# Rescheduling of the attention phase: a new event timetable, with the softmax join split into two events

A Trainium2 kernel in Tile, reviewed for correctness before it was run.

## The reference

~~~python
import math
import jax, jax.numpy as jnp
from jax import lax
import numpy as np
D_MODEL = 1024
BATCH = 1
SEQ = 256
DEPTH = 2
N_A = DEPTH // 2
N_B = DEPTH - N_A
N_DENSE = (DEPTH + 1) // 2
N_MOE = DEPTH // 2
CONV_WIDTH = 3
HEAD_DIM = 64
N_HEADS = D_MODEL // (2 * HEAD_DIM)
V_DIM = 2 * HEAD_DIM
D_FF = 256 * ((8 * D_MODEL // 3 + 255) // 256)
N_EXPERTS = 8
TOP_K = 2
D_FF_EXPERT = 7 * D_MODEL // 2
Q_BLOCK = 128
EPS = 1e-6
kernel_name = "yoco_shortconv_diffattn_moe"
def rmsnorm(x, g):
    xf = x.astype(jnp.float32)
    y = xf * lax.rsqrt(jnp.mean(xf * xf, axis=-1, keepdims=True) + EPS)
    return (y * g.astype(jnp.float32)).astype(x.dtype)
def lambda_init(layer_idx_1based):
    return 0.8 - 0.6 * math.exp(-0.3 * (layer_idx_1based - 1))
def swiglu(h, w_gu, w_down):
    gu = h @ w_gu
    g, u = jnp.split(gu, 2, axis=-1)
    return (jax.nn.silu(g) * u) @ w_down
def short_conv_mixer(h, w_in, conv_w, w_out):
    S = h.shape[1]
    bcv = h @ w_in
    b, c, v = jnp.split(bcv, 3, axis=-1)
    u = c * v
    up = jnp.pad(u, ((0, 0), (CONV_WIDTH - 1, 0), (0, 0)))
    z = up[:, 0:S] * conv_w[0]
    for j in range(1, CONV_WIDTH):
        z = z + up[:, j:j + S] * conv_w[j]
    return (b * z) @ w_out
def shared_kv(stream, ln_kv, w_kv, k_norm):
    Bsz, S, _ = stream.shape
    h = rmsnorm(stream, ln_kv)
    kv = h @ w_kv
    k = kv[..., :2 * N_HEADS * HEAD_DIM].reshape(Bsz, S, N_HEADS, 2, HEAD_DIM)
    k = rmsnorm(k, k_norm)
    v = kv[..., 2 * N_HEADS * HEAD_DIM:].reshape(Bsz, S, N_HEADS, V_DIM)
    return k, v
def diff_attention(h, k, v, w_q, q_norm, lam_params, sub_norm, w_o, lam_init):
    Bsz, S, _ = h.shape
    scale = HEAD_DIM ** -0.5
    q = (h @ w_q).reshape(Bsz, S, N_HEADS, 2, HEAD_DIM)
    q = rmsnorm(q, q_norm) * scale
    lp = lam_params.astype(jnp.float32)
    lam = (jnp.exp(jnp.sum(lp[0] * lp[1])) - jnp.exp(jnp.sum(lp[2] * lp[3])) + lam_init)
    n_blk = S // Q_BLOCK
    qb = q.reshape(Bsz, n_blk, Q_BLOCK, N_HEADS, 2, HEAD_DIM).transpose(1, 0, 2, 3, 4, 5)
    kpos = jnp.arange(S)
    def block(args):
        qi, bi = args
        s = jnp.einsum('bqhcd,bkhcd->bhcqk', qi, k).astype(jnp.float32)
        qpos = bi * Q_BLOCK + jnp.arange(Q_BLOCK)
        mask = kpos[None, :] <= qpos[:, None]
        s = jnp.where(mask, s, -jnp.inf)
        p = jax.nn.softmax(s, axis=-1)
        a = p[:, :, 0] - lam * p[:, :, 1]
        return jnp.einsum('bhqk,bkhe->bqhe', a.astype(v.dtype), v)
    o = lax.map(block, (qb, jnp.arange(n_blk)))
    o = o.transpose(1, 0, 2, 3, 4).reshape(Bsz, S, N_HEADS, V_DIM)
    o = rmsnorm(o, sub_norm) * (1.0 - lam_init)
    return o.reshape(Bsz, S, N_HEADS * V_DIM) @ w_o
def moe_swiglu(h, w_router, w_gu_e, w_down_e):
    logits = (h @ w_router).astype(jnp.float32)
    top_v, top_i = lax.top_k(logits, TOP_K)
    gates = jax.nn.softmax(top_v, axis=-1)
    combine = jnp.sum(jax.nn.one_hot(top_i, N_EXPERTS, dtype=jnp.float32) * gates[..., None], axis=-2)
    combine = combine.astype(h.dtype)
    out = jnp.zeros_like(h)
    for e in range(N_EXPERTS):
        out = out + combine[..., e:e + 1] * swiglu(h, w_gu_e[e], w_down_e[e])
    return out
def setup_inputs(seed: int = 0) -> dict:
    key = jax.random.key(seed)
    ks = jax.random.split(key, 24)
    D = D_MODEL
    f32 = jnp.float32
    def nrm(k, shape, scale):
        return jax.random.normal(k, shape, f32) * scale
    def gain(k, shape):
        return 1.0 + 0.02 * jax.random.normal(k, shape, f32)
    kv_width = 2 * N_HEADS * HEAD_DIM + N_HEADS * V_DIM
    return {
        "x": jax.random.normal(ks[0], (BATCH, SEQ, D), f32),
        "ln_mix": gain(ks[1], (DEPTH, D)),
        "ln_ffn": gain(ks[2], (DEPTH, D)),
        "conv_w_in": nrm(ks[3], (N_A, D, 3 * D), D ** -0.5),
        "conv_w": nrm(ks[4], (N_A, CONV_WIDTH, D), CONV_WIDTH ** -0.5),
        "conv_w_out": nrm(ks[5], (N_A, D, D), D ** -0.5),
        "ln_kv": gain(ks[6], (D,)),
        "w_kv": nrm(ks[7], (D, kv_width), D ** -0.5),
        "k_norm": gain(ks[8], (HEAD_DIM,)),
        "attn_w_q": nrm(ks[9], (N_B, D, 2 * N_HEADS * HEAD_DIM), D ** -0.5),
        "q_norm": gain(ks[10], (N_B, HEAD_DIM)),
        "lam_params": nrm(ks[11], (N_B, 4, HEAD_DIM), 0.1),
        "sub_norm": gain(ks[12], (N_B, V_DIM)),
        "attn_w_o": nrm(ks[13], (N_B, N_HEADS * V_DIM, D), (N_HEADS * V_DIM) ** -0.5),
        "ffn_w_gu": nrm(ks[14], (N_DENSE, D, 2 * D_FF), D ** -0.5),
        "ffn_w_down": nrm(ks[15], (N_DENSE, D_FF, D), D_FF ** -0.5),
        "router_w": nrm(ks[16], (N_MOE, D, N_EXPERTS), D ** -0.5),
        "moe_w_gu": nrm(ks[17], (N_MOE, N_EXPERTS, D, 2 * D_FF_EXPERT), D ** -0.5),
        "moe_w_down": nrm(ks[18], (N_MOE, N_EXPERTS, D_FF_EXPERT, D), D_FF_EXPERT ** -0.5),
    }
def reference(x, ln_mix, ln_ffn, conv_w_in, conv_w, conv_w_out, ln_kv, w_kv, k_norm,
              attn_w_q, q_norm, lam_params, sub_norm, attn_w_o, ffn_w_gu, ffn_w_down,
              router_w, moe_w_gu, moe_w_down):
    k_sh = None
    v_sh = None
    for i in range(DEPTH):
        h = rmsnorm(x, ln_mix[i])
        if i < N_A:
            x = x + short_conv_mixer(h, conv_w_in[i], conv_w[i], conv_w_out[i])
        else:
            j = i - N_A
            x = x + diff_attention(h, k_sh, v_sh, attn_w_q[j], q_norm[j], lam_params[j],
                                   sub_norm[j], attn_w_o[j], lambda_init(i + 1))
        h = rmsnorm(x, ln_ffn[i])
        if i % 2 == 0:
            x = x + swiglu(h, ffn_w_gu[i // 2], ffn_w_down[i // 2])
        else:
            x = x + moe_swiglu(h, router_w[i // 2], moe_w_gu[i // 2], moe_w_down[i // 2])
        if i == N_A - 1:
            k_sh, v_sh = shared_kv(x, ln_kv, w_kv, k_norm)
    return x
_drawn_inputs = setup_inputs
def setup_inputs(seed=0):
    import zlib
    import numpy as np
    out = dict(_drawn_inputs(seed))
    spreads = {}
    factors = {'ln_kv': 2.851, 'k_norm': 4.676, 'q_norm': 2.86, 'sub_norm': 3.72}
    for name, (base, spread) in spreads.items():
        noise = np.random.default_rng([zlib.crc32(name.encode()), seed]).standard_normal(out[name].shape)
        drawn = base * np.exp(spread * noise) if base else spread * noise
        out[name] = __import__('jax').numpy.asarray(drawn.astype(out[name].dtype))
    for name, factor in factors.items():
        out[name] = (out[name] * factor).astype(out[name].dtype)
    return out
~~~

## The kernel before

This version passed the check below.

Parts that the change does not touch are left out, as marked.

~~~python
import math
from contextlib import ExitStack
from functools import partial
import concourse.bass as bass
import concourse.tile as tile
from concourse import mybir
from concourse._compat import with_exitstack
from concourse.masks import make_identity
F32 = mybir.dt.float32
F32R = mybir.dt.float32r
I32 = mybir.dt.int32
AF = mybir.ActivationFunctionType
ALU = mybir.AluOpType
AX = mybir.AxisListType
PSUM = bass.MemoryType.PSUM
P = 128
EPS = 1e-6
NEG = -1e30
CUTS = [(0, 512), (512, 512)]
SPLIT, RAW, ROOMS, PAIRS = 4, 5, 7, 5
ORDER = "YYYBBXXXBBXXBYYSSSSXHH"
WARM, N_WARM = 14, (0, 1, 1)
GROUP, GROUPS, AT_ONCE = 32, 3, 2
AT_FIRST = 6
SLOTS = GROUP * GROUPS
TURNS = [0, 5, 1, 2, 6, 3, 4, 7]
LIGHT = 5
CONV = [6, 7, 10, 13]
ATTENTION = [
    0, 4, 7, 15, 9, 19.01, 21.01, 27.01, 26, 26.01, 27, 32.01, 32, 34, 39, 41, 42, 44, 49, 46, 46.01, 54, 55, 75.03,
    68, 40, 53.02, 52, 70, 56, 63.01, 56.01, 64, 66.02, 72.01, 71, 75.02, 75.04, 75.05, 75.06, 76, 81.02, 86, 90.01,
    89, 98, 72, 81.01, 92.01, 100, 76.01, 83, 82.01, 93, 92, 98.01, 96.01, 103, 103.01, 105.01, 105, 118, 10, 10.01,
    11, 17.01, 17, 19, 20, 21, 27.02, 31, 27.03, 31.02, 31.01, 33, 37, 37.01, 41.01, 41.02, 48, 48.02, 48.01, 48.03,
    53, 53.01, 61, 63, 63.02, 63.03, 64.01, 66.01, 66, 67, 75, 75.01, 78, 79, 79.01, 81, 82, 83.01, 89.01, 90, 94,
    94.01, 94.02, 94.03, 95, 96, 105.02, 111, 111.01, 111.03, 111.02, 111.04, 114, 114.01]
ROUTE = [
    121, 124, 122, 124.01, 122.01, 125, 124.02, 125.01, 124.03, 128.0, 125.03, 128.05, 127, 128.06, 128.02, 128.1,
    128.11, 125.02, 128.01, 128.03, 128.3, 128.31, 128.12, 128.13, 128.17, 128.18, 128.32, 128.33, 128.04, 128.19,
    128.08, 128.09, 128.14, 128.15, 128.22, 128.24, 128.26, 128.28, 128.23, 128.25, 128.27, 128.29, 121.01, 128.16,
    128.21, 128.07, 128.2]
@with_exitstack
def trunk(ctx: ExitStack, tc: tile.TileContext, x, ln_mix, ln_ffn, conv_w_in, conv_w, conv_w_out,
          ln_kv, w_kv, k_norm, attn_w_q, q_norm, lam_params, sub_norm, attn_w_o, ffn_w_gu,
          ffn_w_down, router_w, moe_w_gu, moe_w_down, out):
    nc = tc.nc
    D = x.shape[2]
    KD = D // P
    NT = x.shape[1] // P
    NE = moe_w_gu.shape[1]
    FE = moe_w_down.shape[2]
    F = ffn_w_down.shape[1]
    PE, ACT, DVE = mybir.EngineType.PE, mybir.EngineType.Activation, mybir.EngineType.DVE
    LAM_INIT = 0.8 - 0.6 * math.exp(-0.3)
    assert NT == 2 and KD == 8
    const = ctx.enter_context(tc.tile_pool(name="const", bufs=1))
    small = ctx.enter_context(tc.tile_pool(name="small", bufs=4))
    psum = ctx.enter_context(tc.tile_pool(name="psum", bufs=4, space=PSUM))
    split = ctx.enter_context(tc.tile_pool(name="split", bufs=SPLIT))
    rawp = ctx.enter_context(tc.tile_pool(name="raw", bufs=RAW))
    hTp = ctx.enter_context(tc.tile_pool(name="hT", bufs=3))
    pairs = ctx.enter_context(tc.tile_pool(name="pairs", bufs=PAIRS))
    rooms = ctx.enter_context(tc.tile_pool(name="rooms", bufs=ROOMS))
    n_ = [0]
    def nm(s):
        n_[0] += 1
        return f"{s}_{n_[0]}"
    def room(*dims, dt=F32, pool=rooms):
        t = pool.tile([P, 2048], F32, tag="raw", name=nm("room"))
        t = t.bitcast(dt) if dt is not F32 else t
        names = "abc"[:len(dims)]
        spec = f"p ({' '.join(names)}) -> p {' '.join(names)}"
        return t[:, :math.prod(dims)].rearrange(spec, **dict(zip(names, dims)))
    def bank(tag="B"):
        return psum.tile([P, 512], F32, tag=tag, name=nm("ps" + tag))
    def bank3(tag="B"):
        return bank(tag).rearrange("p (a b) -> p a b", b=P)
    def col_src(w, c0, n):
        return w.rearrange("(k p) n -> p k n", p=P)[:, :, c0:c0 + n]
    def row_src(w, r0, n):
        return w[r0:r0 + n].rearrange("(k p) n -> p k n", p=P)
    def load(src, pieces=1, pool=None):
        if not isinstance(src, tuple):
            m = src.shape[1] // 2
            src = (src[:, :m], src[:, m:])
        got = []
        for part in src:
            a, b = part.shape[1:]
            v = room(a, b, pool=pool() if pool else rawp)
            s = a // pieces
            for i in range(pieces):
                nc.sync.dma_start(v[:, i * s:(i + 1) * s], part[:, i * s:(i + 1) * s])
            got += [v[:, i] for i in range(a)]
        return got
    def in_split():
        r = room(2, 1024, dt=F32R, pool=split)
        return r[:, 0], r[:, 1]
    def in_room():
        r = room(2, 1024, dt=F32R, pool=pairs)
        return r[:, 0], r[:, 1]
    places = [[in_room] * 4, [in_split] * 4]
    def quarter(v, g, place):
        n, b = len(v), v[0].shape[1]
        hi, lo = place()
        got = [tuple(i[:, j * b:(j + 1) * b] for i in (hi, lo)) for j in range(n)]
        whole = bass.AP(tensor=v[0].tensor, offset=v[0].offset, ap=[v[0].ap[0], [1, n * b]])
        def to_hi(j=None):
            if j is None and g is None:
                nc.scalar.activation(hi[:, :n * b], whole, AF.Copy)
            else:
                for j in range(n) if j is None else [j]:
                    nc.scalar.activation(got[j][0], v[j], AF.Copy, scale=1.0 if g is None else g[:, j:j + 1])
        def to_lo(j=None, by=nc.vector):
            if j is None and g is None:
                nc.vector.tensor_sub(lo[:, :n * b], whole, hi[:, :n * b].bitcast(F32))
                return
            for j in range(n) if j is None else [j]:
                if g is None:
                    by.tensor_sub(got[j][1], v[j], got[j][0].bitcast(F32))
                else:
                    by.scalar_tensor_tensor(got[j][1], v[j], g[:, j:j + 1], got[j][0].bitcast(F32),
                                            op0=ALU.mult, op1=ALU.subtract)
        return got, to_hi, to_lo
    def quarters(v, g=None):
        places.append(places.pop(0))
        per = max(1, 1024 // v[0].shape[1])
        return [quarter(v[i:i + per], None if g is None else g[:, i:i + per], place)
                for i, place in zip(range(0, len(v), per), places[0])]
    def halves(v, g=None, fine=False, pool=()):
        got = []
        for q, hi, lo in quarters(v, g):
            for j in range(len(q)) if fine else [None]:
                hi(j)
                lo(j, nc.gpsimd if len(got) + (j or 0) in pool else nc.vector)
            got += q
        return got
    def mm3(ps, xh, xl, wh, wl, first, last):
        nc.tensor.matmul(ps, xh, wh, start=first, stop=False)
        nc.tensor.matmul(ps, xl, wh, start=False, stop=False)
        nc.tensor.matmul(ps, xh, wl, start=False, stop=last)
    def run_at(at, i):
        for p, f in at:
            if p == i:
                f()
    def cols(ps, xT, w, outer="k", at=()):
        n = len(w)
        w0 = w[0][0].shape[1]
        ts_ = range(len(ps))
        order = [(t, k) for k in range(n) for t in ts_] if outer == "k" else [(t, k) for t in ts_ for k in range(n)]
        for i, (t, k) in enumerate(order):
            run_at(at, i)
            xh, xl = xT(t)
            mm3(ps[t][:, :w0], xh[:, k], xl[:, k], *w[k], k == 0, k == n - 1)
    def rows(acc, aT, w, first, last, outer="all", f0=0, at=(), cuts=CUTS):
# ... lines 154 to 168 left out
    xs = [const.tile([P, D], F32, tag=f"x{t}", name=f"x{t}") for t in range(NT)]
# ... lines 170 to 188 left out
    wr = const.tile([P, KD, NE], F32, tag="wr", name="wr")
    nc.sync.dma_start(wr, router_w[0].rearrange("(k p) e -> p k e", p=P))
    ident = const.tile([P, P], F32, tag="ident", name="ident")
    make_identity(nc, ident)
    mhalf = const.tile([P, 16], F32, tag="mhalf", name="mhalf")
    nc.vector.memset(mhalf, -0.5)
    def turned(rows_, name):
        n = rows_.shape[0]
        got = const.tile([P, n], F32, tag=name, name=name)
# ... lines 198 to 204 left out
    neg_lam = const.tile([P, 1], F32, tag="nlam", name="neg_lam")
    def late_consts():
# ... lines 207 to 210 left out
        ls = small.tile([P, 2], F32, tag="ls", name="ls", bufs=1)
        nc.vector.tensor_reduce(ls, lpm, axis=AX.X, op=ALU.add)
        le = small.tile([P, 2], F32, tag="le", name="le", bufs=1)
# ... lines 214 to 217 left out
    def rstd_of(ss, n, scale, pre=None):
        r = small.tile([P, 16], F32, tag="rstd", name=nm("rstd"), bufs=6)[:, :n]
# ... lines 220 to 233 left out
    def rms(xt):
        ss = small.tile([P, 1], F32, tag="ss", name=nm("ss"))
# ... lines 236 to 272 left out
    N = Norm()
# ... lines 274 to 333 left out
    N = Norm()
# ... lines 335 to 347 left out
    groups = [(f, min(512, F - f)) for f in range(0, F, 512)]
    groups.insert(1, groups.pop())
    pend = None
    for gi, (f, n) in enumerate(groups):
        pg = [bank() for _ in range(NT)]
        v = halves(load(col_src(ffn_w_gu[0], f, n)), g_ffn0)
        if gi == 0:
            cols(pg, N.of, v, "t", [(1, N.turn(1, 0, acc)), (3, N.turn(1, 1, acc)), (8, N.rms(0)),
                                    (12, N.rms(1))])
            acc = accs()
        else:
            cols(pg, N.of, v)
        act = []
        for t in range(NT):
            a = act_[:, 2 * (gi % 2) + t]
            nc.scalar.activation(a[:, :n], pg[t][:, :n], AF.Silu, scale=N.r[t])
            act.append(a)
        pu = [bank() for _ in range(NT)]
        cols(pu, N.of, halves(load(col_src(ffn_w_gu[0], F + f, n)), g_ffn0))
        for t in range(NT):
            nc.vector.scalar_tensor_tensor(act[t][:, :n], pu[t][:, :n], N.r[t], act[t][:, :n],
                                           op0=ALU.mult, op1=ALU.mult)
        aT = []
        def turn_act(n=n, act=act, aT=aT, gi=gi):
            for t in range(NT):
                aT.append(glu_T(act[t], n, aT_[gi % 2][:, t, 0], aT_[gi % 2][:, t, 1]))
        if pend:
            rows(acc, pend[0], halves(load(row_src(ffn_w_down[0], pend[1], pend[2]))), gi == 1, False,
                 at=[(4, turn_act)])
        else:
            turn_act()
        pend = (aT, f, n)
    N2 = Norm()
    rows(acc, pend[0], halves(load(row_src(ffn_w_down[0], pend[1], pend[2]))), False, True, "hh",
         at=[(10, N2.turn(0, 0, acc)), (12, N2.turn(0, 1, acc))])
    N = N2
    places[:] = [[in_split] * 4]
    local = ctx.enter_context(tc.tile_pool(name="local", bufs=2, reuse_waits="tile"))
    misc = room(2, 1024)
    heads = [room(2, 4, NT * P, dt=F32R) for _ in range(3)]
    weights = [None, room(4, 2, NT * P)]
    probs = [None, room(2, 8, P, dt=F32R)]
    values = [room(4, 512, dt=F32R, pool=pairs) for _ in range(2)]
    weights[0] = misc[:, 1].rearrange("p (h c n) -> p h c n", h=4, c=2)
    probs[0] = room(2, 4, P, dt=F32R)
    sq_ = [0]
    mask = local.tile([P, 512], F32, tag="ah", name="mask", bufs=1)[:, :2 * P]
    nc.gpsimd.memset(mask, 0.0)
    nc.gpsimd.affine_select(mask[:, P:], mask[:, P:], pattern=[[-1, P]], compare_op=ALU.is_ge,
                            fill=NEG, base=0, channel_multiplier=1)
    class Normed:
        def __init__(self, ps, groups, width, pre):
            self.ps, self.groups, self.width = ps, groups, width
            sq_[0] += 1
            sq = misc[:, 0, sq_[0] % 2 * 512:sq_[0] % 2 * 512 + 512]
            nc.scalar.activation(sq, ps, AF.Square)
            ss = small.tile([P, 8], F32, tag="gss", name=nm("gss"))[:, :groups]
            nc.vector.tensor_reduce(ss, sq.rearrange("p (g w) -> p g w", w=width), axis=AX.X, op=ALU.add)
            self.r = rstd_of(ss, groups, 1.0 / width, pre)
        def scale(self):
            g, w = self.groups, self.width
            self.kn = local.tile([P, 512], F32, tag="act", name=nm("kn"), bufs=3)
            nc.vector.tensor_tensor(self.kn.rearrange("p (g w) -> p g w", w=w),
                                    self.ps.rearrange("p (g w) -> p g w", w=w),
                                    self.r[:, :, None].to_broadcast([P, g, w]), op=ALU.mult)
        def turn(self, g, hi, lo):
            pt = bank3()
            for k in range(4):
                nc.tensor.transpose(pt[:, k], self.kn[:, k * P:(k + 1) * P], ident)
            evac_by(hi, lo, pt, g)
    class Heads:
        def __init__(self, ps, g, room):
            self.ps, self.g, self.n = ps, g, {}
            self.h, self.l = room[:, 0], room[:, 1]
        def norm(self, t):
            def run():
                self.n[t] = Normed(self.ps[t], 8, 64, N.r[t].to_broadcast([P, 8]))
            return run
        def scale(self, t):
            return lambda: self.n[t].scale()
        def turn(self, t):
            s = slice(t * P, (t + 1) * P)
            return lambda: self.n[t].turn(self.g, self.h[:, :, s], self.l[:, :, s])
    def value(ps, t, room):
        return lambda: evac_by(room[:, 2 * t], room[:, 2 * t + 1], ps[t], N.r[t])
    class Softmax:
        def __init__(self, q, k, t):
            self.q, self.k, self.t, self.nk = q, k, t, (t + 1) * P
            self.mx = small.tile([P, 8], F32, tag="mx", name=nm("mx"))
            self.sm = {}
        def scores(self, h0, n):
            q, k, nk = self.q, self.k, self.nk
            qs = slice(self.t * P, (self.t + 1) * P)
            def run():
                ps = [bank(), bank()]
                for h in range(h0, h0 + n):
                    for c in range(2):
                        d = slice(c * 64, c * 64 + 64)
                        mm3(ps[c][:, (h - h0) * nk:(h - h0 + 1) * nk], q.h[d, h, qs], q.l[d, h, qs],
                            k.h[d, h, :nk], k.l[d, h, :nk], True, True)
                for h in range(h0, h0 + n):
                    for c in range(2):
                        s = weights[self.t][:, h, c]
                        nc.vector.tensor_tensor_reduce(
                            out=s, in0=ps[c][:, (h - h0) * nk:(h - h0 + 1) * nk], in1=mask[:, 2 * P - nk:],
                            scale=1.0, scalar=-3.0e38, op0=ALU.add, op1=ALU.max,
                            accum_out=self.mx[:, 2 * h + c:2 * h + c + 1])
                        self.sm[h, c] = s
            return run
        def join(self):
            nmx = small.tile([P, 8], F32, tag="nmx", name=nm("nmx"))
            nc.vector.tensor_scalar(nmx, self.mx, -1.0, None, op0=ALU.mult)
            se = small.tile([P, 8], F32, tag="se", name=nm("se"))
            for h in range(4):
                for c in range(2):
                    j = 2 * h + c
                    s = self.sm[h, c]
                    nc.scalar.activation(s, s, AF.Exp, bias=nmx[:, j:j + 1], accum_out=se[:, j:j + 1])
            self.r = small.tile([P, 4], F32, tag=f"r{self.t}", name=nm("r"), bufs=2)
            nc.vector.reciprocal(self.r, se[:, 0::2])
            c = small.tile([P, 4], F32, tag="c", name=nm("c"))
            nc.vector.reciprocal(c, se[:, 1::2])
            nc.vector.scalar_tensor_tensor(c, c, neg_lam, se[:, 0::2], op0=ALU.mult, op1=ALU.mult)
            self.c = c
        def combine(self):
            c = self.c
            p0, p1 = (weights[self.t][:, :, i] for i in range(2))
            for h in range(4):
                nc.scalar.activation(self.sm[h, 1], self.sm[h, 1], AF.Copy, scale=c[:, h:h + 1])
            nc.gpsimd.tensor_tensor(p0, p0, p1, op=ALU.add)
        def turn(self):
            n = self.t + 1
            self.ph, self.pl = probs[self.t][:, 0], probs[self.t][:, 1]
            for b in range(n):
                pt = bank3()
                for j in range(4):
                    h, kb = divmod(4 * b + j, n)
                    nc.tensor.transpose(pt[:, j], self.sm[h, 0][:, kb * P:(kb + 1) * P], ident)
                evac(self.ph[:, 4 * b:4 * b + 4], self.pl[:, 4 * b:4 * b + 4], pt)
    mixed = {}
    def mix(sm, v, i):
        def run():
            n = sm.t + 1
            po = bank()
            for h in range(4):
                s = slice(h * P, (h + 1) * P)
                for kb in range(n):
                    vh, vl = v[:, 2 * kb], v[:, 2 * kb + 1]
                    mm3(po[:, s], sm.ph[:, h * n + kb], sm.pl[:, h * n + kb], vh[:, s], vl[:, s],
                        kb == 0, kb == n - 1)
            mixed[i, sm.t] = Normed(po, 4, P, sm.r)
        return run
    def out_s(i, t):
        return lambda: mixed[i, t].scale()
    def out_T(i, t):
        return lambda: mixed[i, t].turn(g_o, oT[t][0][:, 4 * i:4 * i + 4], oT[t][1][:, 4 * i:4 * i + 4])
    chunks = [(f, min(2048, FE - f)) for f in range(0, FE, 2048)]
    ring, ahead = [0], []
    ring_ = []
    def new_room():
        if len(ring_) < len(ORDER):
            i = ORDER[len(ring_)]
            ring_.append(last_x if len(ring_) == ORDER.rindex("X") else room(2048, pool={"X": rooms, "Y": pairs, "B": rawp, "S": split, "H": hTp}[i]))
        ring[0] += 1
        return ring_[(ring[0] - 1) % len(ORDER)]
    def by_rows(t):
        return t.rearrange("p (i n) -> p i n", i=2)
    def gate_up_rooms(w, f, n, up):
        src = w.rearrange("(k p) (two n) -> two k p n", p=P, two=2)[up][:, :, f:f + n]
        return [[(slice(0, n), src[k])] for k in range(KD)]
    def down_rooms(w, f, n, apart=False):
        src = w[f:f + n].rearrange("(r p i) n -> r p i n", p=P, i=2)
        if apart:
            return [[(slice(i * D, i * D + D), src[r][:, i]) for i in range(2)] for r in range(n // 256)]
        return [[(None, src[r])] for r in range(n // 256)]
    def load_room(parts):
        r = new_room()
        for c, src in parts:
            nc.sync.dma_start(by_rows(r) if c is None else r[:, c], src)
        return r
    def in_order(experts_, fast=False):
        late_, later_ = [], []
        for j, (gu, down) in enumerate(experts_):
            for f, n in chunks:
                m = len(late_) // 2
                yield from gate_up_rooms(gu, f, n, 0)
                yield from late_[:m]
                yield from gate_up_rooms(gu, f, n, 1)
                yield from late_[m:] or later_
                later_ = []
                late_ = down_rooms(down, f, n, fast and j == NE - 1 and f + n == FE)
                if fast and j + f == 0:
                    yield from late_[:AT_FIRST]
                    later_ = late_[AT_FIRST:]
                    late_ = []
        yield from late_
    numbers = {}
    def weights_of(e):
        if e == 0:
            return moe_w_gu[0, 0], moe_w_down[0, 0]
        return tuple(w[0, bass.ds(numbers[e], 1)].rearrange("o d n -> (o d) n") for w in (moe_w_gu, moe_w_down))
    def all_rooms():
        return in_order((weights_of(e) for e in range(NE)), True)
    srcs = all_rooms()
    def fetch(n):
        for _ in range(n):
            ahead.append(load_room(next(srcs)))
    wq = attn_w_q[0]
    src = [(w_kv, 0, g_kv), (wq, 0, g_mix1), (w_kv, 512, g_kv), (wq, 512, g_mix1), (w_kv, D, g_kv),
           (w_kv, D + 512, g_kv)]
    ps_ = [[bank("A") for _ in range(NT)] for _ in src]
    w_ = [quarters(load(col_src(w, c, 512)), g) for w, c, g in src[:2]]
    fetch(3)
    w_ += [quarters(load(col_src(w, c, 512)), g) for w, c, g in src[2:]]
    w_ += [quarters(load(row_src(attn_w_o[0], f, 512))) for f in (0, 512)]
    k0, q0, k1, q1 = (Heads(ps_[i], g, heads[r]) for i, g, r in ((0, g_k, 0), (1, g_q, 1), (2, g_k, 2), (3, g_q, 0)))
    s00, s01, s10, s11 = (Softmax(q, k, t) for q, k in ((q0, k0), (q1, k1)) for t in range(NT))
    v0, v1 = values
    oT = [new_T() for _ in range(NT)]
    def part(i, j, f):
        return lambda: w_[i][j][f]()
    events = (
        N.turn(1, 0, acc), N.turn(1, 1, acc), N.rms(0), N.rms(1),
        k0.norm(0), k0.norm(1), k0.scale(0), k0.turn(0), k0.scale(1), k0.turn(1),
        q0.norm(0), q0.norm(1), q0.scale(0), q0.turn(0), q0.scale(1), q0.turn(1),
        s00.scores(0, 4), s00.join, s00.combine, s01.scores(0, 2), s01.scores(2, 2), s01.join, s01.combine,
        s00.turn, s01.turn,
        k1.norm(0), k1.norm(1), k1.scale(0), k1.turn(0), k1.scale(1), k1.turn(1),
        q1.norm(0), q1.norm(1), q1.scale(0), q1.turn(0), q1.scale(1), q1.turn(1),
        s10.scores(0, 4), s10.join, s10.combine, s11.scores(0, 2), s11.scores(2, 2), s11.join, s11.combine,
        s10.turn, s11.turn,
        value(ps_[4], 0, v0), value(ps_[4], 1, v0), value(ps_[5], 0, v1), value(ps_[5], 1, v1),
        mix(s00, v0, 0), mix(s01, v0, 0), out_s(0, 0), out_T(0, 0), out_s(0, 1), out_T(0, 1),
        mix(s10, v1, 1), mix(s11, v1, 1), out_s(1, 0), out_T(1, 0), out_s(1, 1), out_T(1, 1),
        *(part(i, j, f) for i in range(1, 8) for j in range(4) for f in (1, 2)))
    events = list(zip(ATTENTION, events))
    def at(i):
        n = {8: 16, 10: 16}.get(i, 1)
        return [((math.floor(p) - 16 * i) // n, f) for p, f in sorted(events, key=lambda e: e[0])
                if 16 * i <= p < 16 * i + 16]
    def of_(i):
        return [p for q in w_[i] for p in q[0]]
    iota = local.tile([P, NT * P], F32, tag="iota", name="iota", bufs=1)
    nc.gpsimd.iota(iota, pattern=[[1, NT * P]], base=1, channel_multiplier=0,
                   allow_small_or_imprecise_dtypes=True)
    info = [small.tile([P, 2], F32, tag=f"info{t}", name=f"info{t}", bufs=1) for t in range(NT)]
    for t in range(NT):
        nc.gpsimd.iota(info[t][:, :1], pattern=[[1, 1]], base=t * P + 1, channel_multiplier=1,
                       allow_small_or_imprecise_dtypes=True)
    dram = ctx.enter_context(tc.tile_pool(name="dram", bufs=1, space=bass.MemoryType.DRAM))
    before = dram.tile([NT * P, D], F32, name="before")
    ones = local.tile([P, P], F32, tag="ones", name="ones", bufs=1)
    nc.gpsimd.memset(ones, 1.0)
    lower = local.tile([P, NE, NE], F32, tag="lower", name="lower", bufs=1)
    nc.gpsimd.memset(lower, 1.0)
    nc.gpsimd.affine_select(lower, lower, pattern=[[1, NE], [-1, NE]], compare_op=ALU.is_ge, fill=0.0,
                            base=-1, channel_multiplier=0)
    last_x = room(2048)
    hf = [untransposed(i).bitcast(F32) for i in new_T()]
    keep = room(2, 1024).rearrange("p a b -> p (a b)")
    tri = keep[:, 15 * P:]
    nc.gpsimd.affine_select(tri, ones, pattern=[[1, P]], compare_op=ALU.is_ge, fill=0.0, base=-1,
                            channel_multiplier=-1)
    posm = local.tile([P, NT, NE], F32, tag="posm", name="posm", bufs=1)
    gate = local.tile([P, NT, NE], F32, tag="gate", name="gate", bufs=1)
    ranks = {}
    def lights(key, p=slice(0, P)):
        n = p.stop - p.start
        other = key[p, None, :].to_broadcast([n, NE, NE])
        own = key[p, :, None].to_broadcast([n, NE, NE])
        gt = small.tile([P, NE, NE], F32, tag="gt", name=nm("gt"), bufs=2)
        nc.vector.tensor_tensor(gt[p], other, own, op=ALU.is_gt)
        eq = small.tile([P, NE, NE], F32, tag="eq", name=nm("eq"), bufs=2)
        nc.vector.tensor_tensor(eq[p], other, own, op=ALU.is_equal)
        nc.vector.tensor_mul(eq[p], eq[p], lower[p])
        nc.vector.tensor_add(gt[p], gt[p], eq[p])
        ranks[0] = rank = small.tile([P, NE], F32, tag="rank", name=nm("rank"))
        nc.vector.tensor_reduce(rank[p], gt[p], axis=AX.X, op=ALU.add)
        light = small.tile([P, NE], F32, tag="light", name=nm("light"), bufs=1)
        nc.vector.tensor_scalar(light[p], rank[p], LIGHT - 0.5, float(GROUP), op0=ALU.is_gt, op1=ALU.mult)
        return light
    class Route:
        def __init__(self, t):
            self.t = t
            self.hf = hf[t].rearrange("p (k n) -> p k n", n=P)
            self.ss = small.tile([P, 2], F32, tag="ss2", name=nm("ss"))
        def residual(self, b):
            residual(acc2, self.t, b)
            if b:
                nc.sync.dma_start(before[self.t * P:self.t * P + P], xs[self.t])
        def turn(self, b):
            self.pt = bank3()
            for k in range(4):
                nc.tensor.transpose(self.pt[:, k], xs[self.t][:, (4 * b + k) * P:(4 * b + k + 1) * P], ident)
        def turned(self, b):
            nc.scalar.activation(self.hf[:, 4 * b:4 * b + 4], self.pt, AF.Copy)
        def rms(self):
            for b in range(2):
                nc.scalar.activation(hf[0][:, :512], xs[self.t][:, b * 512:b * 512 + 512], AF.Square,
                                     accum_out=self.ss[:, b:b + 1])
            nc.gpsimd.tensor_tensor(self.ss[:, 0:1], self.ss[:, 0:1], self.ss[:, 1:2], op=ALU.add)
            self.rstd = rstd_of(self.ss[:, 0:1], 1, 1.0 / D)
            nc.gpsimd.tensor_copy(info[self.t][:, 1:], self.rstd)
        def products(self, b):
            if b == 0:
                self.pl = bank()
            for k in range(4 * b, 4 * b + 4):
                nc.tensor.matmul(self.pl[:, :NE], self.hf[:, k], wr[:, k], start=k == 0, stop=k == KD - 1)
        def choose(self):
            self.lg = pl = small.tile([P, NE], F32, tag="lg", name=nm("lg"))
            nc.vector.tensor_copy(pl, self.pl[:, :NE])
            other = pl[:, None, :].to_broadcast([P, NE, NE])
            own = pl[:, :, None].to_broadcast([P, NE, NE])
            gt = small.tile([P, NE, NE], F32, tag="gt", name=nm("gt"), bufs=2)
            nc.vector.tensor_tensor(gt, other, own, op=ALU.is_gt)
            eq = small.tile([P, NE, NE], F32, tag="eq", name=nm("eq"), bufs=2)
            nc.vector.tensor_tensor(eq, other, own, op=ALU.is_equal)
            nc.vector.tensor_mul(eq, eq, lower)
            nc.vector.tensor_add(gt, gt, eq)
            rank = small.tile([P, NE], F32, tag="rank", name=nm("rank"))
            nc.vector.tensor_reduce(rank, gt, axis=AX.X, op=ALU.add)
            self.sel = local.tile([P, NE], F32, tag=f"sel{self.t}", name=nm("sel"), bufs=1)
            nc.vector.tensor_scalar(self.sel, rank, 2.0, None, op0=ALU.is_lt)
        def place(self):
            pp = bank()
            for t in range(self.t + 1):
                nc.tensor.matmul(pp[:, :NE], tri if t == self.t else ones, way[t].sel, start=t == 0, stop=t == self.t)
            self.pp = pp
        def placed(self):
            pp = self.pp
            nc.vector.scalar_tensor_tensor(posm[:, self.t], pp[:, :NE], 1.0, self.sel, op0=ALU.add, op1=ALU.mult)
        def fits(self):
            last = slice(P - 32, P)
            count, need = (small.tile([P, NE], F32, tag=i, name=nm(i), bufs=1) for i in ("count", "need"))
            nc.vector.tensor_tensor(count[last], self.pp[last, :NE], self.sel[last], op=ALU.add)
            nc.vector.tensor_copy(need[last], count[last])
            nc.vector.memset(need[last, :1], 2.0 * NT * P)
            light = lights(need, last)
            nc.vector.memset(light[last, :1], float(GROUP))
            nc.vector.tensor_add(need[last], count[last], light[last])
            most = small.tile([P, 1], F32, tag="most", name=nm("most"), bufs=1)
            nc.vector.tensor_reduce(most[last], need[last], axis=AX.X, op=ALU.max)
            nc.vector.tensor_copy(first_i[last], most[last])
        def gates(self):
            nc.vector.tensor_scalar(self.lg, self.lg, self.rstd, None, op0=ALU.mult)
            mx = small.tile([P, 1], F32, tag="lmx", name=nm("lmx"))
            nc.vector.tensor_reduce(mx, self.lg, axis=AX.X, op=ALU.max, negate=True)
            self.e = small.tile([P, NE], F32, tag="e", name=nm("e"))
            nc.scalar.activation(self.e, self.lg, AF.Exp, bias=mx)
        def gated(self):
            e = self.e
            nc.vector.tensor_mul(e, e, self.sel)
            es = small.tile([P, 1], F32, tag="es", name=nm("es"))
# ... lines 701 to 703 left out
    first_i = small.tile([P, 1], I32, tag="firsti", name="first_i", bufs=1)
# ... lines 705 to 709 left out
    class Gather:
# ... lines 711 to 715 left out
        def one_hot(self, t):
            o = local.tile([P, P], F32, tag="oh", name=nm("oh"))
# ... lines 718 to 733 left out
        def turn(self, pb, t, groups):
            o = local.tile([P, P], F32, tag="oh", name=nm("oh"))
# ... lines 736 to 741 left out
        def back(self, pb, groups):
            self.way = local.tile([P, NT * P], F32, tag="back", name=nm("back"))
# ... lines 744 to 747 left out
            self.own = small.tile([P, 1], F32, tag="own", name=nm("own"))
# ... lines 749 to 753 left out
        def factors(self, pb):
            for g in range(GROUPS):
                nc.tensor.matmul(pb[:, g:g + 1], every[:, g], self.own, start=True, stop=True)
            self.r = small.tile([P, GROUPS], F32, tag="re", name=nm("re"))
            nc.vector.tensor_copy(self.r, pb[:, :GROUPS])
    class Fetch:
# ... lines 760 to 764 left out
        def one_hot(self):
            self.oh = []
            for t in range(NT):
                o = local.tile([P, P], F32, tag="oh", name=nm("oh"))
                nc.vector.tensor_scalar(o, iota[:, :P], self.pos[t], None, op0=ALU.is_equal)
                self.oh.append(o)
        def numbers(self):
# ... lines 772 to 780 left out
            got = small.tile([P, 4], F32, tag="got", name=nm("got"))
# ... lines 782 to 785 left out
            number = small.tile([P, 1], I32, tag="tokens", name=nm("tokens"))
# ... lines 787 to 790 left out
        def scale(self):
            self.way = local.tile([P, NT * P], F32, tag="back", name=nm("back"))
# ... lines 793 to 852 left out
    aT_e = [local.tile([P, 512], F32, tag="a" + i, name=nm("a" + i), bufs=1) for i in "hlm"]
    H = P // 2
# ... lines 855 to 857 left out
    class Expert:
# ... lines 859 to 872 left out
        def gated(self, n):
            h = n // 4
            self.s = []
            for g in self.groups:
                s = local.tile([P, 512], F32, tag="act", name=nm("act"), bufs=3)
# ... lines 878 to 1016 left out
    most_i = small.tile([P, 1], I32, tag="mosti", name="most_i", bufs=1)
    number_i = small.tile([P, NE], I32, tag="numberi", name="number_i", bufs=1)
    room_for = small.tile([P, NE], F32, tag="roomfor", name="room_for", bufs=1)
    by_turn = [small.tile([P, 2, NE], F32, tag=f"byturn{t}", name=f"by_turn{t}", bufs=1) for t in range(NT)]
    def late():
# ... lines 1022 to 1024 left out
        cnt = small.tile([P, NE], F32, tag="cnt", name="cnt", bufs=1)
        nc.vector.tensor_copy(cnt, pc[:, :NE])
        key = small.tile([P, NE], F32, tag="key", name="key", bufs=1)
# ... lines 1028 to 1033 left out
        most = small.tile([P, 1], F32, tag="most", name=nm("most"), bufs=1)
        nc.vector.tensor_reduce(most, cnt, axis=AX.X, op=ALU.max)
        nc.vector.tensor_copy(most_i, most)
        whose = small.tile([P, NE, NE], F32, tag="whose", name="whose", bufs=1)
        for i, r in enumerate(TURNS):
            nc.vector.tensor_scalar(whose[:, i], rank, float(r), None, op0=ALU.is_equal)
        def in_turn(to, of):
            p = small.tile([P, NE, NE], F32, tag="gt", name=nm("gt"), bufs=2)
            nc.vector.tensor_tensor(p, whose, of[:, None, :].to_broadcast([P, NE, NE]), op=ALU.mult)
            nc.vector.tensor_reduce(to, p, axis=AX.X, op=ALU.add)
        number = small.tile([P, NE], F32, tag="number", name="number", bufs=1)
# ... lines 1045 to 1073 left out
    def overflow():
        for more in range(0, NT * P - (GROUPS - 1) * GROUP, SLOTS):
            ctr = small.tile([P, 1], F32, tag="ctr", name=nm("ctr"), bufs=1)
            nc.vector.memset(ctr, 1.0)
            with tc.For_i(0, NE, 1) as i:
                me = small.tile([P, NE], F32, tag="me", name=nm("me"), bufs=1)
                nc.vector.tensor_scalar(me, iota[:, :NE], ctr, None, op0=ALU.is_equal)
                nc.vector.tensor_scalar(ctr, ctr, 1.0, None, op0=ALU.add)
                after = small.tile([P, NT, NE], F32, tag="after", name=nm("after"), bufs=1)
                nc.vector.scalar_tensor_tensor(after, posm, -float(more), room_for[:, None, :].to_broadcast([P, NT, NE]),
                                               op0=ALU.add, op1=ALU.subtract)
                pg_ = small.tile([P, 2, NT, NE], F32, tag="pg", name=nm("pg_"), bufs=1)
                for j, src in enumerate((after, gate)):
                    nc.vector.tensor_tensor(pg_[:, j], src, me[:, None, :].to_broadcast([P, NT, NE]), op=ALU.mult)
                one = small.tile([P, 2, NT], F32, tag="one", name=nm("one"), bufs=1)
# ... lines 1089 to 1106 left out
_INS = ['x', 'ln_mix', 'ln_ffn', 'conv_w_in', 'conv_w', 'conv_w_out', 'ln_kv', 'w_kv', 'k_norm', 'attn_w_q',
        'q_norm', 'lam_params', 'sub_norm', 'attn_w_o', 'ffn_w_gu', 'ffn_w_down', 'router_w', 'moe_w_gu',
        'moe_w_down']
_OUTS = [((1, 256, 1024), 'float32')]
def kernel(**inputs):
# ... lines 1112 to 1118 left out
    for name in _INS:
        a = _np.ascontiguousarray(inputs[name])
        arrays[f"in_{name}_dram"] = a
        args.append(nc.dram_tensor(f"in_{name}_dram", a.shape, _mybir.dt.from_np(a.dtype), kind="ExternalInput").ap())
    for i, (shape, dtype) in enumerate(_OUTS):
        dt = _mybir.dt.from_np(_np.dtype(dtype))
        args.append(nc.dram_tensor(f"out_{i}_dram", shape, dt, kind="ExternalOutput").ap())
# ... lines 1126 to 1131 left out
~~~

## The change

The change spreads the attention work more evenly between the projection matmuls. `Softmax.join` now ends after the exponentials. A new event, `joined`, takes the reciprocals and the lambda factor later, so VectorE does not wait on ScalarE in the middle of the stream. The `ATTENTION` table gets four more entries and new positions for joins, combines, probability transposes and weight splits, so that each runs when its inputs are ready.

~~~diff
--- before.py
+++ after.py
@@ -26,14 +26,14 @@
 TURNS = [0, 5, 1, 2, 6, 3, 4, 7]
 LIGHT = 5
 CONV = [6, 7, 10, 13]
 ATTENTION = [
-    0, 4, 7, 15, 9, 19.01, 21.01, 27.01, 26, 26.01, 27, 32.01, 32, 34, 39, 41, 42, 44, 49, 46, 46.01, 54, 55, 75.03,
-    68, 40, 53.02, 52, 70, 56, 63.01, 56.01, 64, 66.02, 72.01, 71, 75.02, 75.04, 75.05, 75.06, 76, 81.02, 86, 90.01,
-    89, 98, 72, 81.01, 92.01, 100, 76.01, 83, 82.01, 93, 92, 98.01, 96.01, 103, 103.01, 105.01, 105, 118, 10, 10.01,
-    11, 17.01, 17, 19, 20, 21, 27.02, 31, 27.03, 31.02, 31.01, 33, 37, 37.01, 41.01, 41.02, 48, 48.02, 48.01, 48.03,
-    53, 53.01, 61, 63, 63.02, 63.03, 64.01, 66.01, 66, 67, 75, 75.01, 78, 79, 79.01, 81, 82, 83.01, 89.01, 90, 94,
-    94.01, 94.02, 94.03, 95, 96, 105.02, 111, 111.01, 111.03, 111.02, 111.04, 114, 114.01]
+    0, 4, 7, 15, 9, 19.01, 21.01, 27.01, 26, 28, 27, 32.01, 32, 34, 39, 41, 42, 50, 53.5, 65, 46.01, 48.01, 53, 57,
+    66.3, 74, 78.2, 40, 49.5, 52, 70, 56, 63.01, 56.01, 64, 66.02, 72.01, 71, 75.02, 75.04, 76.5, 79, 84, 76.6,
+    81.02, 86, 89.5, 91.5, 89, 98, 72, 81.01, 88.5, 100, 77, 83, 82.01, 93, 92, 98.01, 96.01, 103, 102.5, 105.01,
+    105, 118, 10, 10.01, 11, 17.01, 17, 19, 20, 21, 27.02, 31, 27.03, 31.02, 31.01, 33, 37, 37.01, 41.01, 41.02, 44,
+    44.01, 46, 46.005, 48, 48.005, 58, 58.01, 60, 60.01, 62, 62.01, 64.01, 64.02, 75, 75.01, 76, 76.001, 78, 78.01,
+    80, 80.01, 90, 90.01, 94, 94.01, 94.02, 94.03, 95, 96, 105.02, 111, 111.01, 111.03, 111.02, 111.04, 114, 114.01]
 ROUTE = [
     121, 124, 122, 124.01, 122.01, 125, 124.02, 125.01, 124.03, 128.0, 125.03, 128.05, 127, 128.06, 128.02, 128.1,
     128.11, 125.02, 128.01, 128.03, 128.3, 128.31, 128.12, 128.13, 128.17, 128.18, 128.32, 128.33, 128.04, 128.19,
     128.08, 128.09, 128.14, 128.15, 128.22, 128.24, 128.26, 128.28, 128.23, 128.25, 128.27, 128.29, 121.01, 128.16,
@@ -462,8 +462,11 @@
                 for c in range(2):
                     j = 2 * h + c
                     s = self.sm[h, c]
                     nc.scalar.activation(s, s, AF.Exp, bias=nmx[:, j:j + 1], accum_out=se[:, j:j + 1])
+            self.se = se
+        def joined(self):
+            se = self.se
             self.r = small.tile([P, 4], F32, tag=f"r{self.t}", name=nm("r"), bufs=2)
             nc.vector.reciprocal(self.r, se[:, 0::2])
             c = small.tile([P, 4], F32, tag="c", name=nm("c"))
             nc.vector.reciprocal(c, se[:, 1::2])
@@ -569,13 +572,13 @@
     events = (
         N.turn(1, 0, acc), N.turn(1, 1, acc), N.rms(0), N.rms(1),
         k0.norm(0), k0.norm(1), k0.scale(0), k0.turn(0), k0.scale(1), k0.turn(1),
         q0.norm(0), q0.norm(1), q0.scale(0), q0.turn(0), q0.scale(1), q0.turn(1),
-        s00.scores(0, 4), s00.join, s00.combine, s01.scores(0, 2), s01.scores(2, 2), s01.join, s01.combine,
+        s00.scores(0, 4), s00.join, s00.joined, s00.combine, s01.scores(0, 2), s01.scores(2, 2), s01.join, s01.joined, s01.combine,
         s00.turn, s01.turn,
         k1.norm(0), k1.norm(1), k1.scale(0), k1.turn(0), k1.scale(1), k1.turn(1),
         q1.norm(0), q1.norm(1), q1.scale(0), q1.turn(0), q1.scale(1), q1.turn(1),
-        s10.scores(0, 4), s10.join, s10.combine, s11.scores(0, 2), s11.scores(2, 2), s11.join, s11.combine,
+        s10.scores(0, 4), s10.join, s10.joined, s10.combine, s11.scores(0, 2), s11.scores(2, 2), s11.join, s11.joined, s11.combine,
         s10.turn, s11.turn,
         value(ps_[4], 0, v0), value(ps_[4], 1, v0), value(ps_[5], 0, v1), value(ps_[5], 1, v1),
         mix(s00, v0, 0), mix(s01, v0, 0), out_s(0, 0), out_T(0, 0), out_s(0, 1), out_T(0, 1),
         mix(s10, v1, 1), mix(s11, v1, 1), out_s(1, 0), out_T(1, 0), out_s(1, 1), out_T(1, 1),
~~~

## The check

The check is the build for the chip, then a run in the instruction-level simulator with its race detector on. The run must end, and the outputs must be finite and agree with the reference within bounds. The ways it can end:

A. it passes
B. a data race: two accesses to the same memory (SBUF, PSUM or DRAM) that nothing orders, a PSUM bank conflict among them
C. a semaphore race: a wait that different increments can meet, or an increment or clear that is not ordered with a wait and can change what the wait sees
D. deadlock or hang: instructions wait on each other for ever, whether the build finds the cycle, the simulator stops, or the run times out
E. NaN or inf turns up in an output or on the way
F. wrong values: finite, but they differ from the reference by more than the check allows
G. a read of memory that was never written or still holds another tile's data, or an access out of bounds
H. the build refuses the kernel: no space, an operand or instruction that the hardware rules do not allow, or a check of the builder such as low-precision accumulation
I. the chip stops the program with an error

## The review, before the run

**Table against events.** There are 66 attention events and 7·4·2 = 56 weight parts, and the new list has 122 numbers, so `zip` drops nothing. Relevant pairings by index:
- 25 `s00.turn` = 74
- 26 `s01.turn` = 78.2
- 39 `s10.scores(0, 4)` = 75.04
- 43 `s11.scores(0, 2)` = 76.6
- 44 `s11.scores(2, 2)` = 81.02
- 49 `s11.turn` = 98

**Softmax order.** Each object keeps scores, join, joined, combine, turn, mix:
- s00: 42, 50, 53.5, 65, 74, 77
- s01: 46.01/48.01, 53, 57, 66.3, 78.2, 83
- s10: 75.04, 76.5, 79, 84, 89, 96.01
- s11: 76.6/81.02, 86, 89.5, 91.5, 98, 103

`self.se` is set before `joined` reads it.

**Small tiles.** `se`, `mx`, `nmx` and `c` have four slots for four objects. `r0` and `r1` have two each. At most two `Normed` results plus the two `N.r` are live, against six `rstd` slots. `kn` never has more than two live of three.

**PSUM.** With t-outer order, which positions such as `k1.norm(0)` at 40 imply, `ps_[2]` is written from 32 and `k0.scale` ends at 26. `ps_[4]` is written from 64 and `k1.scale` ends at 56. `ps_[5][0]` is complete before `value` at 88.5. Tag B holds one or two long-lived banks of four.

**Weight splits.** The moved parts come after their predecessor's last read: w3[1] at 44 after matmuls 42 and 43, w4[0] at 58 after 56 and 57, w5[1] at 76 after 74 and 75. All come before their first use.

**Shared `heads`, `probs` and `values`.** `q1` reuses k0's room at 72.01, after `s01.scores(2, 2)` at 48.01. `probs[1]` is written at 78.2, read at 83 and rewritten at 98. v0 and v1 rows are written before their mixes.

**Shared `weights`: least trust.** `s = weights[self.t][:, h, c]` is indexed only by t, so s01 and s11 use the same `weights[1]`. The rule is that `s01.turn` must precede `s11.scores`. Before the change that was 68 against 76. Now it is 78.2 against 76.6, both in `at(4)`, at positions 14 and 12. The t = 0 pair still holds, 74 against 75.04.

So `s11.scores(0, 2)` overwrites heads 0 and 1 of `weights[1]`. Then `s01.turn` transposes `self.sm[h, 0]`, which for those heads now holds s11's masked raw scores. Heads 2 and 3 are still s01's. This is one tile, so Tile orders the accesses faithfully in the emitted order. It gives no race, no deadlock and no stale-tile error, only the wrong contents.

**What those contents do.** `tensor_tensor_reduce` adds the mask, so future keys in the second block hold about `NEG = -1e30`. These are no longer exponentiated before use. Transpose and hi/lo split keep them finite. `mix(s01, v0, 0)` multiplies them by values of order 3, so `po` is about 1e30 to 1e32 for almost every query row; only the last row has no masked key.

`Normed` then runs `nc.scalar.activation(sq, ps, AF.Square)`. The Trainium skill (ScalarE: Activation LUTs) gives fp32 internal compute, and 1e60 is far above 3.4e38, so `sq` becomes inf, and `ss` after it.

If no check stops on that, an inverse square root turns inf into 0, depending on the hidden `rstd_of`. Two of eight heads would then vanish for tokens 128 to 254. That would be a large finite error, possibly with changed routing. The infinity comes first, so a non-finite intermediate is the likelier first report.

Chances: A 2%, B 1%, C 0%, D 2%, E 60%, F 33%, G 1%, H 1%, I 0%.

Forecast: E

## The result

The version produced NaN or inf.

~~~text
NonfiniteError: dt.float32@psB_409_3186_set:[[512, 128], [1, 512]]_acted has 32512 nonfinite elements, 49.609375%
~~~

## The repair

A later version passed the same check. Against the failing version:

~~~diff
--- before.py
+++ after.py
@@ -22,19 +22,19 @@
 WARM, N_WARM = 14, (0, 1, 1)
 GROUP, GROUPS, AT_ONCE = 32, 3, 2
 AT_FIRST = 6
 SLOTS = GROUP * GROUPS
 TURNS = [0, 5, 1, 2, 6, 3, 4, 7]
 LIGHT = 5
 CONV = [6, 7, 10, 13]
 ATTENTION = [
     0, 4, 7, 15, 9, 19.01, 21.01, 27.01, 26, 28, 27, 32.01, 32, 34, 39, 41, 42, 50, 53.5, 65, 46.01, 48.01, 53, 57,
-    66.3, 74, 78.2, 40, 49.5, 52, 70, 56, 63.01, 56.01, 64, 66.02, 72.01, 71, 75.02, 75.04, 76.5, 79, 84, 76.6,
+    66.3, 74, 77.5, 40, 49.5, 52, 70, 56, 63.01, 56.01, 64, 66.02, 72.01, 71, 75.02, 75.04, 76.5, 79, 84, 78.3,
     81.02, 86, 89.5, 91.5, 89, 98, 72, 81.01, 88.5, 100, 77, 83, 82.01, 93, 92, 98.01, 96.01, 103, 102.5, 105.01,
     105, 118, 10, 10.01, 11, 17.01, 17, 19, 20, 21, 27.02, 31, 27.03, 31.02, 31.01, 33, 37, 37.01, 41.01, 41.02, 44,
     44.01, 46, 46.005, 48, 48.005, 58, 58.01, 60, 60.01, 62, 62.01, 64.01, 64.02, 75, 75.01, 76, 76.001, 78, 78.01,
     80, 80.01, 90, 90.01, 94, 94.01, 94.02, 94.03, 95, 96, 105.02, 111, 111.01, 111.03, 111.02, 111.04, 114, 114.01]
 ROUTE = [
     121, 124, 122, 124.01, 122.01, 125, 124.02, 125.01, 124.03, 128.0, 125.03, 128.05, 127, 128.06, 128.02, 128.1,
     128.11, 125.02, 128.01, 128.03, 128.3, 128.31, 128.12, 128.13, 128.17, 128.18, 128.32, 128.33, 128.04, 128.19,
     128.08, 128.09, 128.14, 128.15, 128.22, 128.24, 128.26, 128.28, 128.23, 128.25, 128.27, 128.29, 121.01, 128.16,
     128.21, 128.07, 128.2]
~~~

## Why

**The shared buffer.** `Softmax.scores` writes to `s = weights[self.t][:, h, c]`. The tile is picked by `t` alone, so `s01` (first head group, t = 1) and `s11` (second group, t = 1) share `weights[1]`. `s01.turn`, which transposes `self.sm[h, 0]` into `probs[1]`, must therefore run before `s11.scores` refills that tile.

**The order the table gave.** In `events`, `s01.turn` has index 26 and `s11.scores(0, 2)` has index 43. The changed `ATTENTION` gives them 78.2 and 76.6. `at` sorts by these numbers, and both lie in 64 to 80, so the scores are emitted at matmul position 12 and the turn at 14. The old table had 68 and 76, which was safe.

**What was read.** `s11.scores(0, 2)` replaced heads 0 and 1. `s11.scores(2, 2)` sits at 81.02, so heads 2 and 3 still held the probabilities of `s01`. `s11.join`, the exponential, sits at 86. So the transpose took raw masked scores for heads 0 and 1. Tile ordered the accesses as emitted, so no race was reported.

**The arithmetic of the message.** For t = 1 the mask covers 256 keys, with `NEG = -1e30` where the key is later than the query. Row p has 127 - p masked keys: rows 0 to 126 have at least one, row 127 has none. `mix(s01, v0, 0)` multiplies -1e30 by ordinary values, which gives about 1e30 or more, still finite. `Normed` then runs `nc.scalar.activation(sq, ps, AF.Square)`, and 1e60 exceeds the fp32 limit of about 3.4e38.

The affected area is 127 rows by two heads of 128 columns: 127 × 256 = 32512. Of 128 × 512 = 65536 elements this is 49.609375%, both as the tool printed. The name `psB_..._acted` over `[[512, 128], [1, 512]]` fits this activation over a whole tag-B bank.

**The repair.** `s01.turn` moves from 78.2 to 77.5 and `s11.scores(0, 2)` from 76.6 to 78.3. The positions become 13 and 14, so the read again precedes the overwrite. This cures the cause; no check is silenced. By the table, moving the scores alone would restore this order, since 78.2 sorts before 78.3 in the same position. Moving the turn alone would not, since 77.5 is still after 76.6. Neither half was run by itself.

The split of `join` into `join` and `joined`, and all the other new positions, are unchanged in the passing version, so they do not cause this failure. The repair adds no guard: the order still rests on two numbers in the table.

**Not settled.** The tool names a tile, not a source line. The attribution to `Square` rests on the `_acted` suffix and the exact count. What the outputs would have held had the run gone on is not shown, since `rstd_of` is partly left out.

## On a chip

It would do harm: the program itself transposes the wrong scores for heads 0 and 1 of query rows 128 to 255, whatever checker watches. The code shows this. The Trainium skill (ScalarE activation tables: per-element evaluation and per-set limits) says that inputs above a function's high threshold use a saturation cubic, so whether the chip's `Square` gives inf or a large finite number there is not shown, and no chip run is shown.

## The review in hindsight

The review was right in cause and letter. The deciding step was to pair each `ATTENTION` number with its event and then test `weights`, whose tile is picked by `t` alone: "Now it is 78.2 against 76.6, both in `at(4)`, at positions 14 and 12." From there it followed the contents rather than stopping at "only the wrong contents": masked scores not yet exponentiated, a mix near 1e30, then `AF.Square`.

One correct step could have been carried further. It wrote "for almost every query row; only the last row has no masked key". With heads 0 and 1 already named, that gives 127 × 256 = 32512 elements, the tool's count exactly. The 33% on wrong values reflected doubt whether the infinity on the way would be reported first; the run shows that it was.

## What to carry to other kernels

When a change only moves entries in a timetable, pair every number with its event and list, for each buffer shared by two users, the last read of the first and the first write of the second. Ordering by the framework protects the order in which the code is emitted, so a read emitted after the next owner's write to the same tile gets the wrong contents without any race report. When a nonfinite count appears, factor it into rows and columns: here 127 × 256 named the causal mask and the two overwritten heads.
